# A change to a kernel

A Trainium2 kernel in Tile. Each change is traced through the code before it is run; then its result is given, and at the end why.

## The inputs

From the reference program:

~~~python
D_MODEL = 1024
BATCH = 1
SEQ = 256
DEPTH = 2
HEAD_DIM = 64
NSA_HEADS = 8
NSA_KV_GROUPS = 2
NSA_HPG = NSA_HEADS // NSA_KV_GROUPS
MOBA_HEADS = 8
CMP_STRIDE = 16
CMP_LEN = 2 * CMP_STRIDE
CMP_HIDDEN = 128
SEL_BLOCK = 64
SEL_TOPK = 16
WINDOW = 512
MOBA_BLOCK = 256
MOBA_TOPK = 3
Q_CHUNK = 128
ROPE_THETA = 10000.0
D_FF = -(-8 * D_MODEL // (3 * 256)) * 256
NEG = -1e30
FORCE_SCORE = 1e4
NSA_QW = NSA_HEADS * HEAD_DIM
NSA_KVW = NSA_KV_GROUPS * HEAD_DIM
NSA_GATEW = NSA_HEADS * 3
MOBA_W = MOBA_HEADS * HEAD_DIM
BRANCH_GATEW = 2 * D_MODEL
IN_SPLITS = (NSA_QW, NSA_KVW, NSA_KVW, NSA_KVW, NSA_KVW, NSA_KVW, NSA_KVW, NSA_GATEW, MOBA_W, MOBA_W, MOBA_W, BRANCH_GATEW)
IN_COLS = NSA_QW + 6 * NSA_KVW + NSA_GATEW + 3 * MOBA_W + BRANCH_GATEW
kernel_name = "nsa_moba_gated_hybrid_trunk"
_drawn_inputs = setup_inputs
def setup_inputs(seed: int = 0) -> dict:
    key = jax.random.key(seed)
    ks = jax.random.split(key, 24)
    def nrm(k, shape, s):
        return jax.random.normal(k, shape, jnp.float32) * s
    L, D, DH = DEPTH, D_MODEL, HEAD_DIM
    positions = (jnp.arange(SEQ, dtype=jnp.int32)[None, :] +
                 jax.random.randint(ks[2], (BATCH, 1), 0, 1024, dtype=jnp.int32)).astype(jnp.int32)
    return {
        "x": nrm(ks[0], (BATCH, SEQ, D), 1.0),
        "c": nrm(ks[1], (BATCH, D), 1.0),
        "positions": positions,
        "w_ada": nrm(ks[3], (L, D, 6 * D), 0.5 * D ** -0.5),
        "b_ada": nrm(ks[4], (L, 6 * D), 0.02),
        "norm_mix": 1.0 + nrm(ks[5], (L, D), 0.02),
        "norm_ffn": 1.0 + nrm(ks[6], (L, D), 0.02),
        "w_in": nrm(ks[7], (L, D, IN_COLS), D ** -0.5),
        "nsa_q_gain": 1.0 + nrm(ks[8], (L, DH), 0.02),
        "nsa_k_gain": 1.0 + nrm(ks[9], (L, DH), 0.02),
        "nsa_cmp_pe": nrm(ks[10], (L, CMP_LEN, DH), 0.1),
        "nsa_cmp_k_w1": nrm(ks[11], (L, CMP_LEN * DH, CMP_HIDDEN), (CMP_LEN * DH) ** -0.5),
        "nsa_cmp_k_w2": nrm(ks[12], (L, CMP_HIDDEN, DH), CMP_HIDDEN ** -0.5),
        "nsa_cmp_v_w1": nrm(ks[13], (L, CMP_LEN * DH, CMP_HIDDEN), (CMP_LEN * DH) ** -0.5),
        "nsa_cmp_v_w2": nrm(ks[14], (L, CMP_HIDDEN, DH), CMP_HIDDEN ** -0.5),
        "moba_q_gain": 1.0 + nrm(ks[15], (L, DH), 0.02),
        "moba_k_gain": 1.0 + nrm(ks[16], (L, DH), 0.02),
        "w_up_nsa": nrm(ks[17], (L, NSA_QW, D), NSA_QW ** -0.5),
        "w_up_moba": nrm(ks[18], (L, MOBA_W, D), MOBA_W ** -0.5),
        "w_out": nrm(ks[19], (L, D, D), D ** -0.5),
        "w_ffn_in": nrm(ks[20], (L, D, 2 * D_FF), D ** -0.5),
        "w_ffn_out": nrm(ks[21], (L, D_FF, D), D_FF ** -0.5),
    }
def setup_inputs(seed=0):
    import zlib
    import numpy as np
    out = dict(_drawn_inputs(seed))
    spreads = {}
    factors = {'norm_mix': 8.0,
     'norm_ffn': 6.443,
     'nsa_q_gain': 8.0,
     'nsa_k_gain': 8.0,
     'nsa_cmp_pe': 8.0,
     'moba_q_gain': 8.0,
     'moba_k_gain': 8.0}
    for name, (base, spread) in spreads.items():
        noise = np.random.default_rng([zlib.crc32(name.encode()), seed]).standard_normal(out[name].shape)
        drawn = base * np.exp(spread * noise) if base else spread * noise
        out[name] = __import__('jax').numpy.asarray(drawn.astype(out[name].dtype))
    for name, factor in factors.items():
        out[name] = (out[name] * factor).astype(out[name].dtype)
    return out
~~~

## The kernel

This version passes the check below. Parts that the changes do not touch are left out, as marked.

~~~python
from contextlib import ExitStack
import concourse.bass as bass
import concourse.tile as tile
from concourse import mybir
from concourse.masks import make_identity
from concourse._compat import with_exitstack
F32 = mybir.dt.float32
F32R = mybir.dt.float32r
BF16 = mybir.dt.bfloat16
I32 = mybir.dt.int32
AF = mybir.ActivationFunctionType
ALU = mybir.AluOpType
AX = mybir.AxisListType
PSUM = bass.MemoryType.PSUM
P = 128
NEG = -1e30
EPS = 1e-6
INV_FREQ = [
    1.0, 0.7498942017555237, 0.5623413324356079, 0.4216965138912201, 0.3162277638912201,
    0.23713736236095428, 0.17782793939113617, 0.1333521455526352, 0.10000000149011612,
    0.07498941570520401, 0.05623412877321243, 0.04216964915394783, 0.03162277862429619,
    0.0237137358635664, 0.017782794311642647, 0.01333521492779255, 0.009999999776482582,
# ... lines 23 to 27 left out
TWO_PI = 6.283185307179586
# ... lines 29 to 32 left out
PHASE = ["start"]
def mark(s):
    PHASE[0] = s
@with_exitstack
def trunk_kernel(ctx, tc, A):
    nc = tc.nc
    L = A["w_in"].shape[0]
    D = A["x"].shape[-1]
    S = A["x"].shape[-2]
    DH = 64
    NT = S // P
    KD = D // P
    DFF = A["w_ffn_out"].shape[1]
    KF = DFF // P
# ... lines 47 to 49 left out
    cp = ctx.enter_context(tc.tile_pool(name="cp", bufs=1))
    xp = ctx.enter_context(tc.tile_pool(name="xp", bufs=1))
    wp = ctx.enter_context(tc.tile_pool(name="wp", bufs=1))
    pc = ctx.enter_context(tc.tile_pool(name="pc", bufs=1))
    tp = ctx.enter_context(tc.tile_pool(name="tp", bufs=1))
    sm = ctx.enter_context(tc.tile_pool(name="sm", bufs=4))
    ps = ctx.enter_context(tc.tile_pool(name="ps", bufs=1, space=PSUM))
    NB = {"acc": 3, "s": 2, "t": 2, "y": 1}
    def bank(tag):
        return ps.tile([P, 512], F32, tag=tag, name="b_" + tag, bufs=NB[tag])
    def piece(dt=F32):
        return pc.tile([P, 512], dt, tag="pc", name="pc", bufs=20)
    def hpiece():
        return pc.tile([P, 512], F32R, tag="hp", name="hp", bufs=8)
    def temp(dt=F32):
        return tp.tile([P, 512], dt, tag="tmp", name="tmp", bufs=6)
    def atemp(dt=F32):
        return tp.tile([P, 512], dt, tag="atmp", name="atmp", bufs=5)
    def small(n, tag, bufs=4):
        return sm.tile([P, n], F32, tag=tag, name=tag, bufs=bufs)
    def v3(t, b):
        return t.rearrange("p (a b) -> p a b", b=b)
    mm = nc.tensor.matmul
    ident = cp.tile([P, P], F32, name="ident")
    make_identity(nc, ident)
    identb = cp.tile([P, P], BF16, name="identb")
    nc.vector.tensor_copy(identb, ident)
    ones = cp.tile([P, P], F32, name="ones")
    nc.vector.memset(ones, 1.0)
    mhalf = cp.tile([P, 1], F32, name="mhalf")
    nc.vector.memset(mhalf, -0.5)
    c_rows = temp()[:KD, :P]
    nc.sync.dma_start(c_rows, A["c"].rearrange("b (k p) -> (b k) p", p=P))
    x = [xp.tile([P, D], F32, name=f"x{t}") for t in range(NT)]
    zb = [cp.tile([P, 512], F32, name=f"zb{i}") for i in range(1)]
    for z in zb:
        nc.gpsimd.memset(z, 0.0)
    th = temp()[:KD, :P]
    nc.scalar.activation(th, c_rows, AF.Tanh, scale=0.5)
    cs = temp()[:KD, :P]
    nc.vector.scalar_tensor_tensor(cs, th, 1.0, c_rows, op0=ALU.add, op1=ALU.mult)
    pb = bank("t")
    nc.tensor.transpose(pb[:, :KD], cs, ident[:KD, :KD])
    cT = cp.tile([P, KD], F32, name="cT")
    nc.vector.tensor_scalar(cT, pb[:, :KD], 0.5, None, op0=ALU.mult)
    norm_rows = temp()[:2 * L * KD, :P]
    pe_rows = temp()[:L * 16, :P]
    normT = cp.tile([P, 2, L, KD], F32, name="normT")
    peT = cp.tile([P, L, 16], F32, name="peT")
    sincos = cp.tile([P, 2, 3, 32], F32, name="sincos")
    nsin = cp.tile([P, 3, 2, 32], F32, name="nsin")
    maskd = cp.tile([P, P], BF16, name="maskd")
    maskc = cp.tile([P, NT, 256], BF16, name="maskc")
    rowv = cp.tile([P, 1], F32, name="rowv")
    def consts_a():
        nc.scalar.dma_start(norm_rows[:L * KD], A["norm_mix"].rearrange("l (k p) -> (l k) p", p=P))
        nc.scalar.dma_start(norm_rows[L * KD:], A["norm_ffn"].rearrange("l (k p) -> (l k) p", p=P))
        b = bank("t")
        nc.tensor.transpose(b[:, :2 * L * KD], norm_rows, ident[:2 * L * KD, :2 * L * KD])
        nc.vector.tensor_copy(normT.rearrange("p a l k -> p (a l k)"), b[:, :2 * L * KD])
    def consts_b():
        nc.scalar.dma_start(pe_rows, A["nsa_cmp_pe"].rearrange("l (j r) d -> (l j) (r d)", r=2))
        posi = cp.tile([P, 3], I32, name="posi")
        nc.gpsimd.memset(posi, 0)
        for t in range(NT):
            nc.scalar.dma_start(posi[:, t:t + 1], pos[t * P:(t + 1) * P].unsqueeze(1))
        pcmp = pos[31:S].unsqueeze(1)
        ncmp = S // 16 - 1
        pcmp = bass.AP(tensor=pos.tensor, offset=pos.offset + 31, ap=[[16, ncmp], [1, 1]])
        for g in range(2):
            nc.scalar.dma_start(posi[g * 32:g * 32 + ncmp, 2:3], pcmp)
        inv = temp()[:, :32]
        iv = A["inv_freq"]
        nc.scalar.dma_start(inv, bass.AP(tensor=iv.tensor, offset=iv.offset, ap=[[0, P], [1, 32]]))
        b = bank("t")
        nc.tensor.transpose(b[:, :L * 16], pe_rows, ident[:L * 16, :L * 16])
        nc.vector.tensor_copy(peT.rearrange("p l j -> p (l j)"), b[:, :L * 16])
        posf = small(3, "posf", 1)
        nc.vector.tensor_copy(posf, posi)
        ang = temp()[:, :96].rearrange("p (a b) -> p a b", b=32)
        kk = temp()[:, :96].rearrange("p (a b) -> p a b", b=32)
        nc.vector.tensor_tensor(ang, posf[:, :, None].to_broadcast([P, 3, 32]),
                                inv[:, None, :].to_broadcast([P, 3, 32]), op=ALU.mult)
        a2 = ang.rearrange("p a b -> p (a b)")
        k2 = kk.rearrange("p a b -> p (a b)")
        MAGIC = 12582912.0
        nc.vector.tensor_scalar(k2, a2, 1.0 / TWO_PI, None, op0=ALU.mult)
        nc.vector.tensor_scalar(k2, k2, MAGIC, None, op0=ALU.add)
        nc.vector.tensor_scalar(k2, k2, -MAGIC, None, op0=ALU.add)
        for c in (C1, C2, C3, C4):
            nc.vector.scalar_tensor_tensor(a2, k2, -c, a2, op0=ALU.mult, op1=ALU.add)
        PIF = 3.1415925
        nc.vector.tensor_scalar(a2, a2, PIF, -PIF, op0=ALU.min, op1=ALU.max)
        nc.scalar.activation(sincos[:, 1].rearrange("p a b -> p (a b)"), a2, AF.Sin)
        nc.vector.tensor_scalar(k2, a2, -1.0, None, op0=ALU.mult)
        nc.vector.tensor_tensor(a2, a2, k2, op=ALU.max)
        nc.vector.tensor_scalar(a2, a2, -1.0, TWO_PI / 4, op0=ALU.mult, op1=ALU.add)
        nc.scalar.activation(sincos[:, 0].rearrange("p a b -> p (a b)"), a2, AF.Sin)
        nc.vector.tensor_scalar(nsin[:, :, 0, :], sincos[:, 1], -1.0, None, op0=ALU.mult)
        nc.vector.tensor_copy(nsin[:, :, 1, :], sincos[:, 1])
        ji = temp(I32)
        nc.gpsimd.iota(ji[:, :P], pattern=[[1, P]], base=0, channel_multiplier=-1)
        nc.vector.tensor_scalar(maskd, ji[:, :P], 0.0, NEG, op0=ALU.is_gt, op1=ALU.mult)
        jc = temp(I32)
        nc.gpsimd.iota(jc.rearrange("p (t h n) -> p t h n", t=NT, h=8),
                       pattern=[[-P, NT], [0, 8], [16, 32]], base=31, channel_multiplier=-1)
        nc.vector.tensor_scalar(maskc.rearrange("p t n -> p (t n)"), jc, 0.0, NEG,
                                op0=ALU.is_gt, op1=ALU.mult)
        pi = small(1, "pi", 1)
        nc.vector.tensor_scalar(pi, ji[:, 0:1], -31.0, None, op0=ALU.is_le)
        nc.vector.tensor_copy(rowv, pi)
    CT, ST = {}, {}
    def rope_tables(l):
        b = bank("t")
        gr = temp()
        for i, nm in enumerate(("nsa_q_gain", "nsa_k_gain", "moba_q_gain", "moba_k_gain")):
# ... lines 166 to 169 left out
        G = gt[:, :256].rearrange("p (a d) -> p a d", d=DH)
        for t in range(3):
            np_, gs_ = (P, slice(0, 4)) if t < 2 else (64, slice(1, 2))
            na = gs_.stop - gs_.start
            ct = cp.tile([P, na, DH], F32, name=f"ct{t}", tag=f"ct{t}")
            st = cp.tile([P, na, DH], F32, name=f"st{t}", tag=f"st{t}")
# ... lines 176 to 185 left out
    WB = {"raw": 3, "hi": 4, "lo": 4}
    def load_raw(srcs, tag="raw"):
        raw = wp.tile([P, 2048], F32, tag=tag, name=tag, bufs=WB[tag])
        for dst, src in srcs:
            nc.sync.dma_start(dst(raw), src)
        return raw
    def load_unit(src, kt, n, split_rows=False):
        w = kt * n
        if split_rows:
            def mk(g):
                return lambda r: r[g * 64:(g + 1) * 64, :w].rearrange("p (k n) -> p k n", k=kt)
# ... lines 197 to 201 left out
        hi = wp.tile([P, 2048], F32R, tag="hi", name="hi", bufs=4)
        lo = wp.tile([P, 2048], F32R, tag="lo", name="lo", bufs=4)
        nc.scalar.activation(hi[:, :w], raw[:, :w], AF.Copy)
        nc.vector.tensor_tensor(lo[:, :w], raw[:, :w], hi[:, :w].bitcast(F32), op=ALU.subtract)
        u.hi = hi[:, :w].rearrange("p (k n) -> p k n", k=kt)
        u.lo = lo[:, :w].rearrange("p (k n) -> p k n", k=kt)
        u.kt, u.n = kt, n
        return u
    def mm3(o, xs, wh, wl, first, last):
        xh, xl = xs
        mm(o, xh, wh, start=first, stop=False)
        mm(o, xh, wl, start=False, stop=False)
        mm(o, xl, wh, start=False, stop=last)
    def proj(o, xs, units):
        n = units[0].n
        seq = [(u, k) for u in units for k in range(u.kt)]
        for i, (u, k) in enumerate(seq):
            mm3(o[:, :n], xs[i], u.hi[:, k], u.lo[:, k], i == 0, i == len(seq) - 1)
    def split_piece(src, scale=None, hp=False):
        hi, lo = (hpiece(), hpiece()) if hp else (piece(F32R), piece(F32R))
        if scale is None:
            nc.scalar.activation(hi, src, AF.Copy)
            nc.vector.tensor_tensor(lo, src, hi.bitcast(F32), op=ALU.subtract)
        else:
            nc.scalar.activation(hi, src, AF.Copy, scale=scale)
            nc.vector.scalar_tensor_tensor(lo, src, scale, hi.bitcast(F32), op0=ALU.mult, op1=ALU.subtract)
        return [(hi[:, j * P:(j + 1) * P], lo[:, j * P:(j + 1) * P]) for j in range(4)]
    ada = {}
    def ada_gen(l):
        r = {}
        ada[l] = r
        for nm in ("sh_m", "A_m", "sh_f", "A_f"):
            r[nm] = cp.tile([P, KD], F32, name=f"{nm}{l}", tag=nm, bufs=2)
        order = [(0, 0), (1, 0), (0, 1), (1, 1), (2, 0), (2, 1), (3, 0), (4, 0), (3, 1), (4, 1), (5, 0), (5, 1)]
        for i, (kind, half) in enumerate(order):
            c0 = kind * D + half * 512
            z = zb[0]
            nc.sync.dma_start(z[0:1, :], A["b_ada"][l:l + 1, c0:c0 + 512])
            acc = tp.tile([P, 512], F32, tag="ada", name="ada", bufs=2)
            for u in range(2):
                raw = load_raw([(lambda r_: r_.rearrange("p (k n) -> p k n", k=4),
                                 A["w_ada"][l, u * 512:(u + 1) * 512, c0:c0 + 512]
                                 .rearrange("(k p) n -> p k n", p=P))],
                               "lo" if l == 0 and i < 2 else "raw")
                for k in range(4):
                    kk = u * 4 + k
                    nc.vector.scalar_tensor_tensor(acc, raw[:, k * 512:(k + 1) * 512], cT[:, kk:kk + 1],
                                                   z if kk == 0 else acc, op0=ALU.mult, op1=ALU.add)
                if u == 0:
                    yield
            b = bank("t")
            ks = slice(half * 4, half * 4 + 4)
            if kind in (2, 5):
                nm = "g_m" if kind == 2 else "g_f"
                if half == 0:
                    r[nm] = tp.tile([P, D], F32, tag="gbc", name="gbc", bufs=1)
                mm(b, ones, acc, start=True, stop=True)
                nc.scalar.activation(r[nm][:, half * 512:(half + 1) * 512], b, AF.Copy)
            else:
                for k in range(4):
                    mm(b[:, k:k + 1], acc[:, k * P:(k + 1) * P], ones[:, 0:1], start=True, stop=True)
                if kind in (0, 3):
                    nc.vector.tensor_copy(r["sh_m" if kind == 0 else "sh_f"][:, ks], b[:, :4])
                else:
                    nm, f = ("A_m", 0) if kind == 1 else ("A_f", 1)
                    nc.vector.scalar_tensor_tensor(r[nm][:, ks], b[:, :4], 1.0, normT[:, f, l, ks],
                                                   op0=ALU.add, op1=ALU.mult)
            yield
    ada_it = {}
    def ada_steps(l, n):
        if l >= L:
            return
        if l not in ada_it:
            ada_it[l] = ada_gen(l)
        pm = PHASE[0]
        mark("ada")
        for _ in range(n):
            next(ada_it[l], None)
        mark(pm)
    def rstd_of(ss, n, mul, add, tag):
        r = small(n, tag)
        nc.vector.tensor_scalar(r, ss, mul, add, op0=ALU.mult, op1=ALU.add)
        nc.gpsimd.tensor_tensor(r, r, mhalf.to_broadcast([P, n]), op=ALU.pow)
        return r
    def h_norm(t):
        xr = [temp(), temp()]
        s2 = small(2, "ssx2")
        ss = small(1, "ssx")
        for i in range(2):
            nc.scalar.activation(xr[i], x[t][:, i * 512:(i + 1) * 512], AF.Square, accum_out=s2[:, i:i + 1])
        nc.vector.tensor_tensor(ss, s2[:, 0:1], s2[:, 1:2], op=ALU.add)
        r = rstd_of(ss, 1, 1.0 / D, EPS, "rx")
        for i in range(2):
            nc.vector.tensor_scalar(xr[i], x[t][:, i * 512:(i + 1) * 512], r, None, op0=ALU.mult)
        return xr
    def h_trans(xr):
        b = bank("t")
        for k in range(4):
            nc.tensor.transpose(b[:, k * P:(k + 1) * P], xr[:, k * P:(k + 1) * P], ident)
        return b
    def h_mod(src, half, Am, SHm):
        h = temp()
        for k in range(4):
            kk = half * 4 + k
            nc.vector.tensor_scalar(h[:, k * P:(k + 1) * P], src[:, k * P:(k + 1) * P], Am[:, kk:kk + 1],
                                    SHm[:, kk:kk + 1], op0=ALU.mult, op1=ALU.add)
        return split_piece(h, hp=True)
    def h_chain(t, Am, SHm):
        pm = PHASE[0]
        mark("hchain")
        xr = h_norm(t)
        res = []
        for half in range(2):
            res += h_mod(h_trans(xr[half]), half, Am, SHm)
        mark(pm)
        return res
    hk = cp.tile([P, 64], F32, name="hk")
    hv = cp.tile([P, 128], F32, name="hv")
    kbd_tok = cp.tile([64, 128], F32, name="kbd_tok")
    vbd = [cp.tile([P, 128], F32, name=f"vbd{u}") for u in range(2)]
    kbd = cp.tile([P, 64], F32, name="kbd")
    for z in (hk, hv, kbd_tok, *vbd):
        nc.gpsimd.memset(z, 0.0)
    def rope(dst, src, nh, ci, t, rows=P):
        s3 = src.rearrange("p (h d) -> p h d", d=DH)
        s4 = src.rearrange("p (h two d) -> p h two d", two=2, d=32)
        tmp = temp()
        n = nh * DH
        ctb = CT[t][:rows, ci, None, :].to_broadcast([rows, nh, DH])
        stb = ST[t][:rows, ci, None, :].rearrange("p o (two d) -> p o two d", two=2).to_broadcast([rows, nh, 2, 32])
        tmp2 = temp()
        nc.vector.tensor_tensor(tmp[:rows, :n].rearrange("p (h d) -> p h d", d=DH), s3, ctb, op=ALU.mult)
        nc.vector.tensor_tensor(tmp2[:rows, :n].rearrange("p (h two d) -> p h two d", two=2, d=32),
                                s4[:, :, ::-1, :], stb, op=ALU.mult)
        return tmp[:rows, :n], tmp2[:rows, :n]
    def sumsq(srcs, n, tag):
        sq = temp()
        o = 0
        for s, w in srcs:
            nc.scalar.activation(sq[:, o:o + w], s, AF.Square)
            o += w
        ss = small(n, tag)
        nc.vector.tensor_reduce(ss, v3(sq[:, :o], DH), op=ALU.add, axis=AX.X)
        return ss
    def part(o, xs, u, k0, first, last):
        for k in range(u.kt):
            mm3(o[:, :u.n], xs[k0 + k], u.hi[:, k], u.lo[:, k], first and k == 0, last and k == u.kt - 1)
    def sublayer_mix(l, h):
        W = A["w_in"][l]
        mark(f"{l}grpA")
        def win(c0, n, kh):
            return load_unit(W[kh * 512:(kh + 1) * 512, c0:c0 + n], 4, n)
        kT, vsw, gates, qaT, rqa = {}, {}, {}, {}, {}
        yaT, ybT = {}, {}
        qbT, kbT, vb, rqb = {}, {}, {}, {}
        E = [atemp(), atemp()]
        def heads_T(src):
            bt = bank("t")
            for p in range(4):
                nc.tensor.transpose(bt[:, p * P:(p + 1) * P], src[:, p * P:(p + 1) * P], ident)
            d = piece()
            nc.scalar.activation(d, bt, AF.Copy)
            return d
        def post_grpA(t, b1, b2):
# ... lines 366 to 385 left out
            v = sm.tile([P, 2, 128], F32, tag="vsw", name="vsw", bufs=2)
# ... lines 387 to 389 left out
            g = sm.tile([P, 24], F32, tag="gates", name="gates", bufs=2)
# ... lines 391 to 401 left out
            kt_ = sm.tile([P, 2, 128], F32, tag="kT", name="kT", bufs=2)
            nc.scalar.activation(kt_.rearrange("p a b -> p (a b)"), bt[:, :256], AF.Copy)
            kT[t] = kt_
        def post_qa(t, b):
            ss = sumsq([(b, 512)], 8, "ss8")
            rqa[t] = rstd_of(ss, 8, 1.0, DH * EPS, "rqa")
            a, c = rope(None, b, 8, 0, t)
            q = temp()
            nc.vector.tensor_tensor(q.rearrange("p (c g d) -> p g c d", c=4, g=2),
                                    a.rearrange("p (g c d) -> p g c d", g=2, c=4),
                                    c.rearrange("p (g c d) -> p g c d", g=2, c=4), op=ALU.add)
            qaT[t] = heads_T(q)
        def post_qb(t, b):
            ss = sumsq([(b, 512)], 8, "ss8")
            rqb[t] = rstd_of(ss, 8, 1.0, DH * EPS, "rqb")
            a, c = rope(None, b, 8, 2, t)
            nc.vector.tensor_tensor(a, a, c, op=ALU.add)
            qbT[t] = heads_T(a)
        def post_kb(t, b):
            ss = sumsq([(b, 512)], 8, "ss8")
            r = rstd_of(ss, 8, 1.0 / DH, EPS, "rkb")
            a, c = rope(None, b, 8, 3, t)
            nc.vector.tensor_tensor(a, a, c, op=ALU.add)
            nc.vector.tensor_tensor(v3(a, DH), v3(a, DH), r[:, :, None].to_broadcast([P, 8, DH]), op=ALU.mult)
            kbT[t] = heads_T(a)
        def post_vb(t, b):
            v = piece()
            nc.scalar.activation(v, b, AF.Copy)
            vb[t] = v
        tg = {}
        def mk_gbr(c):
            def post(t, b):
                g = piece()
                nc.scalar.activation(g, b, AF.Tanh, scale=0.5)
                tg[(c, t)] = g
            return post
        def dense(c0, n, post, label, after=None):
            us = [win(c0, n, 0), win(c0, n, 1)]
            for t in range(NT):
                b = bank("acc")
                for i, u in enumerate(us):
                    mark(f"{l}{label}")
                    part(b, h[t], u, 4 * i, i == 0, i == 1)
                    if i == 1:
                        post(t, b)
                    yield
            if after:
                after()
        def mlp():
            mark(f"{l}mlp")
            for kv, nm in ((0, "k"), (1, "v")):
                raw = load_raw([(lambda r_: r_.rearrange("p (j h) -> p j h", h=128),
                                 A[f"nsa_cmp_{nm}_w1"][l].rearrange("(j p) h -> p j h", p=P))])
                w1 = raw.rearrange("p (j h) -> p j h", h=128)
                w2 = sm.tile([P, DH], F32, tag="w2", name="w2", bufs=2)
                nc.sync.dma_start(w2, A[f"nsa_cmp_{nm}_w2"][l])
                b = bank("s")
                o = b[:, :30].rearrange("p (g i) -> p g i", g=2)
                for j in range(16):
                    Ej = E[j // 8].rearrange("p (c i j) -> p c i j", c=4, j=8)
                    i0 = j // 8
                    mm(o, w1[:, j], Ej[:, kv * 2:kv * 2 + 2, i0:i0 + 15, j % 8], start=(j == 0), stop=(j == 15))
                hx = small(30, "hx", 2)
                nc.scalar.activation(hx, b[:, :30], AF.Copy)
                h2 = small(30, "h2", 2)
                nc.scalar.activation(h2, b[:, :30], AF.Square)
                nc.vector.tensor_scalar(h2, h2, 0.044715, 1.0, op0=ALU.mult, op1=ALU.add)
                nc.vector.tensor_tensor(h2, h2, hx, op=ALU.mult)
                nc.scalar.activation(h2, h2, AF.Tanh, scale=0.7978845608028654)
                nc.vector.scalar_tensor_tensor(h2, h2, 1.0, hx, op0=ALU.add, op1=ALU.mult)
                h23 = h2.rearrange("p (g i) -> p g i", g=2)
                if kv == 0:
                    nc.vector.tensor_scalar(hk.rearrange("p (g i) -> p g i", g=2)[:, :, :15], h23, 0.5, None,
                                            op0=ALU.mult)
                    b = bank("s")
                    mm(b[:64, :64], hk, w2, start=True, stop=True)
                    sq = small(64, "sqc", 1)
                    ss = small(1, "ssc", 1)
                    nc.scalar.activation(sq[:64], b[:64, :64], AF.Square, accum_out=ss[:64])
                    r = small(1, "rc", 1)
                    nc.vector.tensor_scalar(r[:64], ss[:64], 1.0 / DH, EPS, op0=ALU.mult, op1=ALU.add)
                    nc.gpsimd.tensor_tensor(r[:64], r[:64], mhalf[:64], op=ALU.pow)
                    a, c = rope(None, b[:64, :64], 1, 0, 2, rows=64)
                    for g in range(2):
                        pr = slice(g * 32, g * 32 + 32)
                        nc.vector.tensor_tensor(a[pr], a[pr], c[pr], op=ALU.add)
                        nc.vector.tensor_scalar(kbd_tok[pr, g * 64:(g + 1) * 64], a[pr], r[pr], None, op0=ALU.mult)
                    bt = bank("t")
                    nc.tensor.transpose(bt[:, :64], kbd_tok, ident[:64, :64])
                    nc.scalar.activation(kbd, bt[:, :64], AF.Copy)
                else:
                    for u in range(2):
                        nc.vector.tensor_scalar(hv.rearrange("p (u g i) -> p u g i", u=2, g=2)[:, u, :, :15], h23,
                                                0.5, None, op0=ALU.mult)
                    b = bank("s")
                    mm(b[:, :64], hv, w2, start=True, stop=True)
                    for u in range(2):
                        for g in range(2):
                            pr = slice(u * 64 + g * 32, u * 64 + g * 32 + 32)
                            nc.scalar.activation(vbd[u][pr, g * 64:(g + 1) * 64], b[pr, :64], AF.Copy)
        def scores(s, t, nh, qs, ks):
            nk = (t + 1) * P
            for i in range(nh):
                so = s[:, i * nk:(i + 1) * nk]
                if t == 0:
                    mm(so, qs(i), ks(i, 0), start=True, stop=False)
                else:
                    mm(so[:, :P], qs(i), ks(i, 0), start=True, stop=True)
                    mm(so[:, P:], qs(i), ks(i, 1), start=True, stop=False)
                mm(so[:, t * P:], identb, maskd, start=False, stop=True)
        def softmax_T(s, t, nh, rbc, cols, gate):
            nk = (t + 1) * P
            s3 = s[:, :nh * nk].rearrange("p (h k) -> p h k", k=nk)
            nm = small(4, "nm")[:, :nh]
            nc.vector.tensor_reduce(nm, s3, op=ALU.max, axis=AX.X, negate=True)
            nb = small(4, "nb")[:, :nh]
            rbc(nb, nm)
            pt = atemp()
            rs = small(4, "rs")[:, :nh]
            p3 = pt.rearrange("p (h k) -> p h k", h=nh)
            for i in range(nh):
                nc.scalar.activation(p3[:, i], s3[:, i], AF.Exp, bias=nb[:, i:i + 1], scale=cols[i],
                                     accum_out=rs[:, i:i + 1])
            ri = small(4, "ri")[:, :nh]
            nc.vector.reciprocal(ri, rs)
            if gate is not None:
                gate(ri)
            if t == 0:
                nc.vector.tensor_tensor(p3, p3, ri[:, :, None].to_broadcast([P, nh, nk]), op=ALU.mult)
            else:
                for i in range(nh):
                    nc.scalar.activation(p3[:, i], p3[:, i], AF.Copy, scale=ri[:, i:i + 1])
            bt = bank("t")
            for c in range(4):
                nc.tensor.transpose(bt[:, c * P:(c + 1) * P], pt[:, c * P:(c + 1) * P], ident)
            d = atemp()
            nc.scalar.activation(d, bt, AF.Copy)
            return d
        def pb(a):
            return a.rearrange("p (c b) -> p c b", b=2)
        def nsa_cmp(t):
            q = v3(qaT[t], P)
            rq = rqa[t]
            rq_pg = rq.rearrange("p (g c) -> p c g", g=2)
            s = bank("s")
            mm(s[:, :256], identb, maskc[:, t, :], start=True, stop=False)
            for p in range(4):
                mm(s[:, p * 64:(p + 1) * 64], q[:, p], kbd, start=False, stop=(p == 3))
            sc = atemp()
            sc4 = sc[:, :256].rearrange("p (c g n) -> p c g n", g=2, n=32)
            nc.vector.tensor_tensor(sc4, s[:, :256].rearrange("p (c g n) -> p c g n", g=2, n=32),
                                    rq_pg[:, :, :, None].to_broadcast([P, 4, 2, 32]), op=ALU.mult)
            nm = small(8, "nmc", 2)
            sc3 = v3(sc[:, :256], 32)
            nc.vector.tensor_reduce(nm, sc3, op=ALU.max, axis=AX.X, negate=True)
            nc.vector.tensor_tensor(sc3, sc3, nm[:, :, None].to_broadcast([P, 8, 32]), op=ALU.add)
            nc.scalar.activation(sc[:, :256], sc[:, :256], AF.Exp)
            rs = small(8, "rsc", 2)
            nc.vector.tensor_reduce(rs, sc3, op=ALU.add, axis=AX.X)
            nc.vector.reciprocal(rs, rs)
            gt = gates[t].rearrange("p (g c b) -> p c g b", g=2, b=3)
            rs2 = rs.rearrange("p (c g) -> p c g", g=2)
            nc.vector.tensor_tensor(rs2, rs2, gt[:, :, :, 0], op=ALU.mult)
            nc.vector.tensor_tensor(sc3, sc3, rs[:, :, None].to_broadcast([P, 8, 32]), op=ALU.mult)
            bt = bank("t")
            for c in range(2):
                nc.tensor.transpose(bt[:, c * P:(c + 1) * P], sc[:, c * P:(c + 1) * P], ident)
            pcT = sm.tile([P, 256], F32, tag="pcT", name="pcT", bufs=2)
            nc.scalar.activation(pcT, bt[:, :256], AF.Copy)
            return pcT
        def nsa():
            for t in range(NT):
                mark(f"{l}nsa")
                pcT = nsa_cmp(t)
                yield
                q = v3(qaT[t], P)
                rq = rqa[t]
                rqv = rq.rearrange("p (g c) -> p g c", g=2)
                gv = gates[t].rearrange("p (g c b) -> p g c b", g=2, b=3)
                npair = 2 if t == 0 else 1
                nh = 2 * npair
                y = None
                for p0 in range(0, 4, npair):
                    pts = {}
                    for g in range(2):
                        mark(f"{l}nsa")
                        pr = slice(g * 64, g * 64 + 64)
                        s = bank("s")
                        scores(s, t, nh, lambda i: q[pr, p0 + i // 2], lambda i, kt_: kT[kt_][pr, i % 2])
                        def rbc(nb, nm):
                            nc.vector.tensor_tensor(pb(nb), pb(nm),
                                                    rqv[:, g, p0:p0 + npair, None].to_broadcast([P, npair, 2]),
                                                    op=ALU.mult)
                        def gate(ri):
                            nc.vector.tensor_tensor(pb(ri), pb(ri), gv[:, g, p0:p0 + npair, 1:3], op=ALU.mult)
                        cols = [rq[:, g * 4 + p0 + i // 2:g * 4 + p0 + i // 2 + 1] for i in range(nh)]
                        pts[g] = softmax_T(s, t, nh, rbc, cols, gate)
                        yield
                    if y is None:
                        y = bank("y")
                    mark(f"{l}nsa")
                    for p in range(p0, p0 + npair):
                        yo = y[:, p * P:(p + 1) * P]
                        mm(yo, vbd[p % 2], pcT[:, (p // 2) * P:(p // 2 + 1) * P], start=True, stop=False)
                        keys = [(br, kt_) for br in range(2) for kt_ in range(t + 1)]
                        for i, (br, kt_) in enumerate(keys):
                            for g in range(2):
                                pr = slice(g * 64, g * 64 + 64)
                                c = ((p - p0) * 2 + br) * (t + 1) + kt_
                                mm(yo[pr], vsw[kt_][:, br, pr], pts[g][:, c * P:(c + 1) * P],
                                   start=False, stop=(i == len(keys) - 1))
                yaT[t] = split_piece(y)
        def moba():
            for t in range(NT):
                q = v3(qbT[t], P)
                rq = rqb[t]
                npair = 4 if t == 0 else 2
                rqv = rq.rearrange("p (c g) -> p g c", g=2)
                y = None
                for p0 in range(0, 4, npair):
                    pts = {}
                    for g in range(2):
                        mark(f"{l}moba")
                        pr = slice(g * 64, g * 64 + 64)
                        s = bank("s")
                        scores(s, t, npair, lambda i: q[pr, p0 + i], lambda i, kt_: v3(kbT[kt_], P)[pr, p0 + i])
                        def rbc(nb, nm):
                            nc.vector.tensor_tensor(nb, nm, rqv[:, g, p0:p0 + npair], op=ALU.mult)
                        cols = [rq[:, 2 * (p0 + i) + g:2 * (p0 + i) + g + 1] for i in range(npair)]
                        pts[g] = softmax_T(s, t, npair, rbc, cols, None)
                        yield
                    if y is None:
                        y = bank("y")
                    mark(f"{l}moba")
                    for p in range(p0, p0 + npair):
                        for g in range(2):
                            pr = slice(g * 64, g * 64 + 64)
                            hh = 2 * p + g
                            for kt_ in range(t + 1):
                                c = (p - p0) * (t + 1) + kt_
                                mm(y[pr, p * P:(p + 1) * P], vb[kt_][:, hh * 64:(hh + 1) * 64],
                                   pts[g][:, c * P:(c + 1) * P], start=(kt_ == 0), stop=(kt_ == t))
                ybT[t] = split_piece(y)
        rope_tables(l)
        cA = [(512, 512), (1024, 280), (0, 512)]
        if l == 0:
            bs = {(j, t): bank(tg_) for (j, t), tg_ in zip([(j, t) for j in range(3) for t in range(NT)],
                                                          ["acc", "acc", "acc", "y", "s", "s"])}
            for half in range(2):
                if half:
                    ada_steps(0, 4)
                    start_h(1, h)
                mark("0grpA")
                us = [win(c0, n, half) for c0, n in cA]
                for j in range(3):
                    for t in range(NT):
                        part(bs[(j, t)], h[t], us[j], 4 * half, half == 0, half == 1)
                        if half and j == 1:
                            post_grpA(t, bs[(0, t)], bs[(1, t)])
                        if half and j == 2:
                            post_qa(t, bs[(2, t)])
        else:
            u1 = [win(*cA[0], kh) for kh in range(2)]
            u2 = [win(*cA[1], kh) for kh in range(2)]
            for t in range(NT):
                b1 = bank("acc")
                proj(b1, h[t], u1)
                b2 = bank("acc")
                proj(b2, h[t], u2)
                post_grpA(t, b1, b2)
            for _ in dense(0, 512, post_qa, "qa"):
                pass
        mlp()
        def fill():
            yield from dense(1304, 512, post_qb, "qkv_b")
            ada_steps(l, 2)
            yield from dense(1816, 512, post_kb, "qkv_b")
            ada_steps(l, 2)
            yield from dense(2328, 512, post_vb, "qkv_b")
            ada_steps(l, 2)
            for c in range(4):
                yield from dense(2840 + c * 512, 512, mk_gbr(c), "gbr")
                ada_steps(l, 2 if c < 3 else 0)
        F = fill()
        for _ in nsa():
            next(F, None)
        for _ in moba():
            next(F, None)
            next(F, None)
        for _ in F:
            pass
        mark(f"{l}ups")
        un, um = [], []
        wn = A["w_up_nsa"][l].rearrange("(g p d) n -> g d p n", g=2, d=DH)
        for c in range(2):
            cs_ = slice(c * 512, (c + 1) * 512)
            un.append(load_unit([wn[g, :, :, cs_] for g in range(2)], 4, 512, split_rows=True))
            um.append(load_unit(A["w_up_moba"][l][:, cs_], 4, 512))
        mT = []
        for t in range(NT):
            res = []
            for c in range(2):
                ba = bank("acc")
                proj(ba, yaT[t], [un[c]])
                bb = bank("acc")
                proj(bb, ybT[t], [um[c]])
                m1, m2 = temp(), temp()
                nc.vector.scalar_tensor_tensor(m1, tg[(c, t)], 1.0, ba, op0=ALU.add, op1=ALU.mult)
                nc.vector.scalar_tensor_tensor(m2, tg[(2 + c, t)], 1.0, bb, op0=ALU.add, op1=ALU.mult)
                nc.vector.tensor_tensor(m1, m1, m2, op=ALU.add)
                res += split_piece(h_trans(m1), 0.5, hp=True)
            mT.append(res)
        mark(f"{l}wout")
        WO = A["w_out"][l]
        us = {}
# ... lines 717 to 720 left out
        for t in range(NT):
            for c in range(2):
                b = bank("acc")
                proj(b, mT[t], [us[(c, 0)], us[(c, 1)]])
                resid(t, c, b, ada[l]["g_m"])
            hf.append(h_chain(t, ada[l]["A_f"], ada[l]["sh_f"]))
        return hf
    def resid(t, c, b, g):
        cs_ = slice(c * 512, (c + 1) * 512)
        r = temp()
        nc.vector.tensor_tensor(r, b, g[:, cs_], op=ALU.mult)
        nc.vector.tensor_tensor(x[t][:, cs_], x[t][:, cs_], r, op=ALU.add)
    def sublayer_ffn(l, h):
        mark(f"{l}ffn_in")
        W = A["w_ffn_in"][l]
        aT = {t: [] for t in range(NT)}
        c0 = 0
        while c0 < DFF:
            n = min(512, DFF - c0)
            kt = 2048 // n
            ug = [load_unit(W[i * kt * P:(i + 1) * kt * P, c0:c0 + n], kt, n) for i in range(KD // kt)]
            uu = [load_unit(W[i * kt * P:(i + 1) * kt * P, DFF + c0:DFF + c0 + n], kt, n) for i in range(KD // kt)]
            for t in range(NT):
                bg = bank("acc")
                proj(bg, h[t], ug)
                bu = bank("acc")
                proj(bu, h[t], uu)
                th = temp()
                nc.scalar.activation(th[:, :n], bg[:, :n], AF.Silu)
                nc.vector.tensor_tensor(th[:, :n], th[:, :n], bu[:, :n], op=ALU.mult)
                bt = bank("t")
                for k in range(n // P):
                    nc.tensor.transpose(bt[:, k * P:(k + 1) * P], th[:, k * P:(k + 1) * P], ident)
                hi, lo = piece(F32R), piece(F32R)
                nc.scalar.activation(hi[:, :n], bt[:, :n], AF.Copy)
                nc.vector.tensor_tensor(lo[:, :n], bt[:, :n], hi[:, :n].bitcast(F32), op=ALU.subtract)
                aT[t] += [(hi[:, j * P:(j + 1) * P], lo[:, j * P:(j + 1) * P]) for j in range(n // P)]
            if c0 < 1024:
                ada_steps(l, 2)
            else:
                ada_steps(l + 1, 2)
            c0 += n
        mark(f"{l}ffn_out")
        WO = A["w_ffn_out"][l]
        nu = KF // 2
        bs = {(0, 0): bank("s"), (0, 1): bank("s"), (1, 0): bank("y"), (1, 1): bank("acc")}
        def ff(t, i, u):
            for k in range(2):
                kk = 2 * i + k
                for c in range(2):
                    cs_ = slice(c * 512, (c + 1) * 512)
                    mm3(bs[(t, c)], aT[t][kk], u.hi[:, k, cs_], u.lo[:, k, cs_], kk == 0, kk == KF - 1)
        for i in range(nu - 4):
            u = load_unit(WO[i * 256:(i + 1) * 256], 2, D)
# ... lines 775 to 778 left out
        for t in range(NT):
            for i in range(4):
                ff(t, nu - 4 + i, us[i])
            for c in range(2):
                resid(t, c, bs[(t, c)], ada[l]["g_f"])
                if l == L - 1:
                    cs_ = slice(c * 512, (c + 1) * 512)
                    nc.sync.dma_start(out[t * P:(t + 1) * P, cs_], x[t][:, cs_])
            if l < L - 1:
                hn.append(h_chain(t, ada[l + 1]["A_m"], ada[l + 1]["sh_m"]))
        return hn
    xT = {}
    def start_x():
        for t in range(NT):
            nc.sync.dma_start(x[t], x_in[t * P:(t + 1) * P])
        for t in range(NT):
            xr = h_norm(t)
            for half in range(2):
                d = piece()
                nc.scalar.activation(d, h_trans(xr[half]), AF.Copy)
                xT[(t, half)] = d
    def start_h(half, h):
        mark("hchain")
        for t in range(NT):
            h[t] += h_mod(xT[(t, half)], half, ada[0]["A_m"], ada[0]["sh_m"])
    consts_a()
    ada_steps(0, 2)
    start_x()
    ada_steps(0, 2)
    h = [[], []]
    start_h(0, h)
    consts_b()
    for l in range(L):
        h = sublayer_mix(l, h)
        h = sublayer_ffn(l, h)
_INS = ["x", "c", "positions", "w_ada", "b_ada", "norm_mix", "norm_ffn", "w_in",
        "nsa_q_gain", "nsa_k_gain", "nsa_cmp_pe", "nsa_cmp_k_w1", "nsa_cmp_k_w2",
        "nsa_cmp_v_w1", "nsa_cmp_v_w2", "moba_q_gain", "moba_k_gain",
        "w_up_nsa", "w_up_moba", "w_out", "w_ffn_in", "w_ffn_out"]
def kernel(**inputs):
# ... lines 819 to 823 left out
    for name in _INS:
        a = np.ascontiguousarray(inputs[name])
        arrays["in_" + name] = a
        aps[name] = nc.dram_tensor("in_" + name, a.shape, mybir.dt.from_np(a.dtype), kind="ExternalInput").ap()
    arrays["in_inv_freq"] = np.array(INV_FREQ, np.float32)
    aps["inv_freq"] = nc.dram_tensor("in_inv_freq", (32,), F32, kind="ExternalInput").ap()
    shape = tuple(inputs["x"].shape)
    aps["out"] = nc.dram_tensor("out_0", shape, F32, kind="ExternalOutput").ap()
# ... lines 832 to 836 left out
~~~

## The check

Each version is built for the chip and then run in the instruction-level simulator with its race detector on. The run must end, and the outputs must be finite and agree with the reference within bounds. A version can fail by a data race, a semaphore race, a deadlock, NaN or inf, wrong values, a read of memory that it has not written, or a refusal by the build. The simulator fills memory that was never written with NaN and refuses most reads of bytes that still belong to an earlier tile. Tile gives a tile its slot at its first write; tiles of one tag take their slots in the order in which the code first writes them, while other ready work may be reordered; a deadlock over slots is found when the kernel is built. The race detector takes semaphore waits and drains, with what follows from them, as order. Queue order serves between TensorE's matmuls and transposes, except in the row-tile case below; on another engine it does not order a compute instruction's write after an earlier compute instruction's read, whatever the distance. It also counts as data races, when nothing orders them, two engines on one PSUM bank and 32-partition quadrant, reads included; two matmuls from different row tiles of one tiling mode into one bank and quadrant; and two Pool instructions in which different Q7 cores both read or both write the same 16 partitions, the cores being counted from each operand's start partition. A wait on an engine's compute instruction covers its earlier compute instructions. Most reads of SBUF or PSUM bytes last written under another tensor's name are refused, padding included.

## Change 1, to the kernel above

~~~diff
--- before.py
+++ after.py
@@ -81,7 +81,7 @@
     c_rows = temp()[:KD, :P]
     nc.sync.dma_start(c_rows, A["c"].rearrange("b (k p) -> (b k) p", p=P))
     x = [xp.tile([P, D], F32, name=f"x{t}") for t in range(NT)]
-    zb = [cp.tile([P, 512], F32, name=f"zb{i}") for i in range(1)]
+    zb = [cp.tile([P, 512], F32, name=f"zb{i}") for i in range(2)]
     for z in zb:
         nc.gpsimd.memset(z, 0.0)
     th = temp()[:KD, :P]
@@ -232,40 +232,52 @@
         ada[l] = r
         for nm in ("sh_m", "A_m", "sh_f", "A_f"):
             r[nm] = cp.tile([P, KD], F32, name=f"{nm}{l}", tag=nm, bufs=2)
-        order = [(0, 0), (1, 0), (0, 1), (1, 1), (2, 0), (2, 1), (3, 0), (4, 0), (3, 1), (4, 1), (5, 0), (5, 1)]
-        for i, (kind, half) in enumerate(order):
-            c0 = kind * D + half * 512
-            z = zb[0]
-            nc.sync.dma_start(z[0:1, :], A["b_ada"][l:l + 1, c0:c0 + 512])
-            acc = tp.tile([P, 512], F32, tag="ada", name="ada", bufs=2)
+        pairs = [((0, 0), (1, 0)), ((0, 1), (1, 1)), ((2, 0), (2, 1)),
+                 ((3, 0), (4, 0)), ((3, 1), (4, 1)), ((5, 0), (5, 1))]
+        for i, pair in enumerate(pairs):
+            cols = [kind * D + half * 512 for kind, half in pair]
+            accs = []
+            for j, c0 in enumerate(cols):
+                nc.sync.dma_start(zb[j][0:1, :], A["b_ada"][l:l + 1, c0:c0 + 512])
+                accs.append(tp.tile([P, 512], F32, tag="ada", name="ada", bufs=2))
             for u in range(2):
-                raw = load_raw([(lambda r_: r_.rearrange("p (k n) -> p k n", k=4),
-                                 A["w_ada"][l, u * 512:(u + 1) * 512, c0:c0 + 512]
-                                 .rearrange("(k p) n -> p k n", p=P))],
-                               "lo" if l == 0 and i < 2 else "raw")
+                raws = []
+                for j, c0 in enumerate(cols):
+                    src = A["w_ada"][l, u * 512:(u + 1) * 512, c0:c0 + 512].rearrange("(k p) n -> p k n", p=P)
+                    if l == 0 and i == 1:
+                        ws = [piece() for _ in range(4)]
+                        for k in range(4):
+                            nc.sync.dma_start(ws[k], src[:, k, :])
+                    else:
+                        raw = load_raw([(lambda r_: v3(r_, 512), src)], "lo" if l == 0 and i == 0 else "raw")
+                        ws = [raw[:, k * 512:(k + 1) * 512] for k in range(4)]
+                    raws.append(ws)
                 for k in range(4):
                     kk = u * 4 + k
-                    nc.vector.scalar_tensor_tensor(acc, raw[:, k * 512:(k + 1) * 512], cT[:, kk:kk + 1],
-                                                   z if kk == 0 else acc, op0=ALU.mult, op1=ALU.add)
+                    for j in range(2):
+                        nc.vector.scalar_tensor_tensor(accs[j], raws[j][k], cT[:, kk:kk + 1],
+                                                       zb[j] if kk == 0 else accs[j],
+                                                       op0=ALU.mult, op1=ALU.add)
                 if u == 0:
                     yield
-            b = bank("t")
-            ks = slice(half * 4, half * 4 + 4)
-            if kind in (2, 5):
-                nm = "g_m" if kind == 2 else "g_f"
-                if half == 0:
-                    r[nm] = tp.tile([P, D], F32, tag="gbc", name="gbc", bufs=1)
-                mm(b, ones, acc, start=True, stop=True)
-                nc.scalar.activation(r[nm][:, half * 512:(half + 1) * 512], b, AF.Copy)
-            else:
-                for k in range(4):
-                    mm(b[:, k:k + 1], acc[:, k * P:(k + 1) * P], ones[:, 0:1], start=True, stop=True)
-                if kind in (0, 3):
-                    nc.vector.tensor_copy(r["sh_m" if kind == 0 else "sh_f"][:, ks], b[:, :4])
+            for (kind, half), acc in zip(pair, accs):
+                b = bank("t")
+                ks = slice(half * 4, half * 4 + 4)
+                if kind in (2, 5):
+                    nm = "g_m" if kind == 2 else "g_f"
+                    if half == 0:
+                        r[nm] = tp.tile([P, D], F32, tag="gbc", name="gbc", bufs=1)
+                    mm(b, ones, acc, start=True, stop=True)
+                    nc.scalar.activation(r[nm][:, half * 512:(half + 1) * 512], b, AF.Copy)
                 else:
-                    nm, f = ("A_m", 0) if kind == 1 else ("A_f", 1)
-                    nc.vector.scalar_tensor_tensor(r[nm][:, ks], b[:, :4], 1.0, normT[:, f, l, ks],
-                                                   op0=ALU.add, op1=ALU.mult)
+                    for k in range(4):
+                        mm(b[:, k:k + 1], acc[:, k * P:(k + 1) * P], ones[:, 0:1], start=True, stop=True)
+                    if kind in (0, 3):
+                        nc.vector.tensor_copy(r["sh_m" if kind == 0 else "sh_f"][:, ks], b[:, :4])
+                    else:
+                        nm, f = ("A_m", 0) if kind == 1 else ("A_f", 1)
+                        nc.vector.scalar_tensor_tensor(r[nm][:, ks], b[:, :4], 1.0, normT[:, f, l, ks],
+                                                       op0=ALU.add, op1=ALU.mult)
             yield
     ada_it = {}
     def ada_steps(l, n):
@@ -455,7 +467,7 @@
                 w1 = raw.rearrange("p (j h) -> p j h", h=128)
                 w2 = sm.tile([P, DH], F32, tag="w2", name="w2", bufs=2)
                 nc.sync.dma_start(w2, A[f"nsa_cmp_{nm}_w2"][l])
-                b = bank("s")
+                b = bank("y")
                 o = b[:, :30].rearrange("p (g i) -> p g i", g=2)
                 for j in range(16):
                     Ej = E[j // 8].rearrange("p (c i j) -> p c i j", c=4, j=8)
@@ -473,7 +485,7 @@
                 if kv == 0:
                     nc.vector.tensor_scalar(hk.rearrange("p (g i) -> p g i", g=2)[:, :, :15], h23, 0.5, None,
                                             op0=ALU.mult)
-                    b = bank("s")
+                    b = bank("y")
                     mm(b[:64, :64], hk, w2, start=True, stop=True)
                     sq = small(64, "sqc", 1)
                     ss = small(1, "ssc", 1)
@@ -493,7 +505,7 @@
                     for u in range(2):
                         nc.vector.tensor_scalar(hv.rearrange("p (u g i) -> p u g i", u=2, g=2)[:, u, :, :15], h23,
                                                 0.5, None, op0=ALU.mult)
-                    b = bank("s")
+                    b = bank("y")
                     mm(b[:, :64], hv, w2, start=True, stop=True)
                     for u in range(2):
                         for g in range(2):
@@ -571,9 +583,6 @@
             return pcT
         def nsa():
             for t in range(NT):
-                mark(f"{l}nsa")
-                pcT = nsa_cmp(t)
-                yield
                 q = v3(qaT[t], P)
                 rq = rqa[t]
                 rqv = rq.rearrange("p (g c) -> p g c", g=2)
@@ -597,9 +606,10 @@
                         cols = [rq[:, g * 4 + p0 + i // 2:g * 4 + p0 + i // 2 + 1] for i in range(nh)]
                         pts[g] = softmax_T(s, t, nh, rbc, cols, gate)
                         yield
+                    mark(f"{l}nsa")
                     if y is None:
+                        pcT = nsa_cmp(t)
                         y = bank("y")
-                    mark(f"{l}nsa")
                     for p in range(p0, p0 + npair):
                         yo = y[:, p * P:(p + 1) * P]
                         mm(yo, vbd[p % 2], pcT[:, (p // 2) * P:(p // 2 + 1) * P], start=True, stop=False)
@@ -649,7 +659,7 @@
                                                           ["acc", "acc", "acc", "y", "s", "s"])}
             for half in range(2):
                 if half:
-                    ada_steps(0, 4)
+                    ada_steps(0, 2)
                     start_h(1, h)
                 mark("0grpA")
                 us = [win(c0, n, half) for c0, n in cA]
@@ -674,14 +684,14 @@
         mlp()
         def fill():
             yield from dense(1304, 512, post_qb, "qkv_b")
-            ada_steps(l, 2)
+            ada_steps(l, 1)
             yield from dense(1816, 512, post_kb, "qkv_b")
-            ada_steps(l, 2)
+            ada_steps(l, 1)
             yield from dense(2328, 512, post_vb, "qkv_b")
-            ada_steps(l, 2)
+            ada_steps(l, 1)
             for c in range(4):
                 yield from dense(2840 + c * 512, 512, mk_gbr(c), "gbr")
-                ada_steps(l, 2 if c < 3 else 0)
+                ada_steps(l, 1 if c in (0, 2) else 0)
         F = fill()
         for _ in nsa():
             next(F, None)
@@ -755,10 +765,10 @@
                 nc.scalar.activation(hi[:, :n], bt[:, :n], AF.Copy)
                 nc.vector.tensor_tensor(lo[:, :n], bt[:, :n], hi[:, :n].bitcast(F32), op=ALU.subtract)
                 aT[t] += [(hi[:, j * P:(j + 1) * P], lo[:, j * P:(j + 1) * P]) for j in range(n // P)]
-            if c0 < 1024:
-                ada_steps(l, 2)
+            if c0 == 0:
+                ada_steps(l, 3)
             else:
-                ada_steps(l + 1, 2)
+                ada_steps(l + 1, 1)
             c0 += n
         mark(f"{l}ffn_out")
         WO = A["w_ffn_out"][l]
@@ -802,9 +812,9 @@
         for t in range(NT):
             h[t] += h_mod(xT[(t, half)], half, ada[0]["A_m"], ada[0]["sh_m"])
     consts_a()
-    ada_steps(0, 2)
+    ada_steps(0, 1)
     start_x()
-    ada_steps(0, 2)
+    ada_steps(0, 1)
     h = [[], []]
     start_h(0, h)
     consts_b()
~~~

### Trace

1. Hunks in order.
 - `zb`: one tile becomes two in `cp` (+2048 B per partition).
 - `ada_gen`: 12 items become 6 pairs. It touches `zb[j]`, tag `ada` (2 slots), tags `lo`/`raw`, eight `pc` pieces per step for `l == 0 and i == 1`, bank `t`, and `A_*`, `sh_*`, `gbc`.
 - `mlp`: three `bank("s")` become `bank("y")` (1 bank).
 - `nsa`: `nsa_cmp(t)` and its `yield` move to after the first two `softmax_T` calls of each t.
 - `sublayer_mix`: `ada_steps(0, 4)` becomes 2.
 - `fill`: step counts 2,2,2,2,2,2,0 become 1,1,1,1,0,1,0.
 - `sublayer_ffn`: 3 steps at `c0 == 0`, otherwise 1 step of `l + 1`.
 - Start: 2+2 becomes 1+1.

2. `zb`. The memset `for z in zb` covers both tiles whole, then row 0 is overwritten by the `b_ada` DMA under the same name. Do rows 1 to 127 stay zero? Nothing else writes them, so the later `ones` matmul sums the bias once. Tile orders the next row-0 DMA after the `kk == 0` read. Closed.

3. Slots in `ada_gen`. Two `ada` tiles are live per pair, and the tag has 2 slots. Pair i+1 writes its tiles only after pair i's matmuls have been emitted, so each wait is on earlier code. Pair 0 uses `lo` tiles: 2 per step against 4 slots. Other pairs take 2 `raw` per step against 3, and neither is read after the yield. For pair 1 the pieces are 8 + 8, with the four `xT` pieces still live: 4 + 16 = 20 = `bufs=20`, and the first 8 are free for release after their reads. No wait reaches forward.

4. Operands. `src[:, k, :]` is [128, 512], matching `ws[k]`. `raws[j][k]` has the same shape. The STT has SBUF inputs starting at partition 0 and a [P,1] scalar `cT[:, kk:kk + 1]`. The four one-column matmuls write disjoint columns and never accumulate later, so clearing the has-written bits does no harm: the Trainium skill (PSUM page) says that `first_mm` clears bits and not data. Closed.

5. `mlp` on bank `y`. At l=0, `bs[(1, 1)]` holds `y` and is last read in `post_grpA(1, ...)`, before `mlp()`. Within `mlp`, the first `b` is read by `hx` and `h2` before the next `bank("y")`. The k branch's bank is read by Square and `rope` before the v branch asks for one. In `nsa`, `y = bank("y")` comes after all of these. At l=1 the earlier holder was layer 0's `bs[(1, 0)]`, read out by `resid`. One bank serialises the work but forms no cycle.

6. `nsa` move. At the new point, `pts[0]` and `pts[1]` hold two `atmp` slots and `sc` takes a third of 5; the `E` tiles have no reader after `mlp`. `pcT` is made when `y is None`, which is the first `p0`, and is kept for later ones. `nsa_cmp` takes an `s` bank after both scores banks have had their readers emitted. Closed.

7. Does losing two yields starve `moba`? `nsa` yields 4 at t=0 and 8 at t=1, which is 12. Each `dense` yields 4 times. Twelve `next(F)` calls therefore cover `qb`, `kb` and `vb`, and `post_vb(1, b)` runs just before the twelfth yield. `qbT`, `kbT` and `vb` are complete for both t when `moba` starts. Exact, with no missing key.

8. Generator steps at layer 0. The first `next` stops at `if u == 0: yield`, the second at the final `yield`, so a pair takes 2 steps. Steps 1-2 are pair 0, 3-4 pair 1, 5-6 pair 2 (`g_m`), 7-8 pair 3 (`(3, 0), (4, 0)`), 9-10 pair 4 (`(3, 1), (4, 1)`), 11-12 pair 5 (`g_f`).
 - Start: 1 + 1 = 2. Pair 0 is done, and `start_h(0, h)` reads columns 0:4 of `A_m` and `sh_m`. Good.
 - `if half: ada_steps(0, 2)`: 4 in total. Pair 1 is done and `start_h(1, h)` reads columns 4:8. Good.
 - `fill`: 1 after qb (5), 1 after kb (6), 1 after vb (7), then `1 if c in (0, 2) else 0` gives c=0 (8), c=1 none, c=2 (9), c=3 none. The total is 9.

9. Is pair 4 finished before its consumer? `resid(t, c, b, ada[l]["g_m"])` needs pair 2, which is done. Then `hf.append(h_chain(t, ada[l]["A_f"], ada[l]["sh_f"]))` loops over both halves, and `h_mod` reads `Am[:, kk:kk + 1]` for kk = 4..7 at half 1. Those columns are written only after u=1 of pair 4, in step 10. Step 9 has run only its u=0 part. Step 10 comes from `ada_steps(l, 3)` at `c0 == 0` in `sublayer_ffn`, which is called after `sublayer_mix` returns.

10. Could other code supply the step? The old count here was 2+2+4+12 = 20 of 24, exactly ten items through `(4, 1)`, so the old version needed no further call. The new half-sized equivalent is 10, and the code gives 9. Lines 717 to 720 are left out, in the stretch that must fill `us` and create `hf`; the printed lines show no call. The new ffn count also fits 9 + 3 = 12.

11. Layer 1, briefly. DFF = 2816, so c0 takes 0, 512, 1024, 1536, 2048, 2560. Five later trips give layer 1 five steps: pairs 0 and 1 are complete before `h_chain(... ada[l + 1]["A_m"] ...)`, and pair 2 is half done. Its `fill` adds 5, making 10, so pair 4 is complete. Only layer 0 is short. `gbc` has one slot: layer 1's `g_m` is written in its step 6, after layer 0's `g_f` has been read. Closed.

12. What do columns 4:8 contain at layer 0? `A_f` and `sh_f` are `cp` tiles with their own tags and 2 slots. Layer 0 is the first user of its slot and only columns 0:4 have been written, by pair 3. No earlier tile has put finite values there. Program order puts the later write after this read, so Tile's dependencies cannot supply it. `nc.vector.tensor_scalar(h[...], ..., Am[:, kk:kk + 1], SHm[:, kk:kk + 1], ...)` reads bytes never written.

13. Weighing. Slots, banks and yields close. The step shortfall is certain on every schedule: layer 0's first `h_chain` at half 1 reads columns 4:8 of `A_f` and `sh_f` one generator step too early. The forecast is a read of never-written memory. The NaN filling those bytes would be its consequence in the FFN input, so a report as NaN is the nearest alternative.

Verdict before the run: it reads memory that it has not written, or goes out of bounds (chance of passing: 4 in 100).

### Result

The version read memory that it had not written, or went out of bounds.

~~~text
RuntimeError: Attempt to read data for sbuf tensor A_f0_131 (id: 36) accessed memory that's uninitialized
~~~

## Trying a fix

Step 9 found this fault: `A_f0_131` is layer 0's `A_f`, whose columns 4:8 wait for generator step 10 while the new `fill` stops at 9. One more step inside `fill` must come before `h_chain`; the gap at c=1 is the place, ahead of both consumers.

~~~diff
--- before.py
+++ after.py
@@ -692,5 +692,5 @@
             for c in range(4):
                 yield from dense(2840 + c * 512, 512, mk_gbr(c), "gbr")
-                ada_steps(l, 1 if c in (0, 2) else 0)
+                ada_steps(l, 1 if c < 3 else 0)
         F = fill()
         for _ in nsa():
~~~

Layer 0 now reaches 4 + 6 = 10 steps, so pair 4 writes columns 4:8 of `A_f` and `sh_f` before `h_chain`. Layer 1 reaches 5 + 6 = 11; step 11 only starts pair 5, and step 12, which writes `g_f` into the single `gbc` slot, still follows the `g_m` reads. The surplus `next` calls in the FFN do nothing. A slot or race fault hidden behind this early stop is the remaining risk, and a modest one. Chance of passing: 88 in 100.

The patched version passed the check.

The pass confirms that the extra call in `fill` completes pair 4 in time and that no further fault stops the check; the patched version was not run on a chip. The patch cures the fault. It keeps all parts of the change, and layer 1 now starts pair 5 inside `fill`. One more step immediately before the first `h_chain` in `sublayer_mix` would also serve.

## Why change 1 failed

A value must be written earlier in program order than its use, since Tile's dependencies follow that order. This comes from the code, and the refusal bears it out. Before the change, the calls in `fill` finished item `(4, 1)` ahead of the FFN norm. A chip would be harmed: the code would scale and shift half of layer 0's FFN input by whatever SBUF held (not run).

The trace in hindsight. The forecast was right. Steps 8 and 9 decided it by counting the calls; step 12 tied the shortfall to unwritten columns.

Step 3 is false in "the four `xT` pieces still live". `start_h(0, h)` has already read the two half-0 pieces before pair 1 is traced, so two remain live, and with 16 pieces that makes 18 of 20, not 20.

Step 1 is false in saying that the `yield` after `nsa_cmp(t)` moves: the diff deletes it and adds none, as step 7 rightly counts.

Step 10 rested on left-out lines 717 to 720 holding no call, and the message bears that out. The patched version keeps the bank `y`, `zb` and `nsa` moves, so its pass settles those doubts for the simulator.

To carry over. When a change regroups the work inside a generator that callers advance by fixed counts, recount the calls made before each consumer and check that they reach the step that writes every column it reads.
